# A change to a kernel

A Trainium2 kernel in raw Bass for eight cores. Each change is traced through the code before it is run; then its result is given, and at the end why.

## The inputs

From the reference program:

~~~python
D_MODEL = 1024
BATCH = 16
SEQ = 2048
DEPTH = 4
D_FF = 2816
FFN_RES_WEIGHT = 0.5
CONV_A_CH = 512
CONV_A_WIDTH = 31
CONV_B_CH = 512
CONV_B_WIDTH = 3
NSA_HEADS = 16
NSA_KV_GROUPS = 1
NSA_HEADS_PER_GROUP = NSA_HEADS // NSA_KV_GROUPS
HEAD_DIM = 64
CMP_BLOCK = 32
CMP_STRIDE = 16
CMP_HIDDEN = 128
SLC_BLOCK = 64
SLC_TOPK = 16
WINDOW = 512
Q_BLOCK = 128
POOL_WINDOWS = (2, 4, 8, 16)
POOL_GROUP_CH = 64
POOL_CH = len(POOL_WINDOWS) * POOL_GROUP_CH
REL_BUCKETS = 32
REL_MAX_DIST = 128
DN_ALPHA = (2 * DEPTH) ** 0.25
DN_BETA = (8 * DEPTH) ** -0.25
N_EVEN = (DEPTH + 1) // 2
N_ODD = DEPTH // 2
EVEN_IN = 2 * CONV_A_CH + 3 * CONV_B_CH
EVEN_OUT = CONV_A_CH + CONV_B_CH
NSA_Q = NSA_HEADS * HEAD_DIM
KV_W = NSA_KV_GROUPS * HEAD_DIM
NSA_GATES = 3 * NSA_HEADS
ODD_IN = NSA_Q + 6 * KV_W + NSA_GATES + POOL_CH
ODD_OUT = NSA_Q + POOL_CH
NEG_INF = -1e30
FORCE = 1e30
kernel_name = 'hybrid_conv_nsa_pool_macaron'
def setup_inputs(seed: int = 0) -> dict:
    key = jax.random.key(seed)
    keys = iter(jax.random.split(key, 40))
    def nrm(shape, scale):
        return jax.random.normal(next(keys), shape, jnp.float32) * scale
    D = D_MODEL
    return {
        'x': nrm((BATCH, SEQ, D), 1.0),
        'c': nrm((BATCH, D), 1.0),
        'ada_w': nrm((DEPTH, D, 9 * D), 0.2 * D ** -0.5),
        'ada_b': nrm((DEPTH, 9 * D), 0.02),
        'ln_g': 1.0 + nrm((DEPTH, 3, D), 0.02),
        'ln_b': nrm((DEPTH, 3, D), 0.02),
        'ffn_w_gate': nrm((DEPTH, 2, D, D_FF), D ** -0.5),
        'ffn_w_up': nrm((DEPTH, 2, D, D_FF), D ** -0.5),
        'ffn_w_down': nrm((DEPTH, 2, D_FF, D), DN_BETA * D_FF ** -0.5),
        'ev_w_in': nrm((N_EVEN, D, EVEN_IN), D ** -0.5),
        'ev_conv_a_w': nrm((N_EVEN, CONV_A_WIDTH, CONV_A_CH), CONV_A_WIDTH ** -0.5),
        'ev_conv_a_b': nrm((N_EVEN, CONV_A_CH), 0.02),
        'ev_norm_a_g': 1.0 + nrm((N_EVEN, CONV_A_CH), 0.02),
        'ev_norm_a_b': nrm((N_EVEN, CONV_A_CH), 0.02),
        'ev_conv_b_w': nrm((N_EVEN, CONV_B_WIDTH, CONV_B_CH), CONV_B_WIDTH ** -0.5),
        'ev_w_out': nrm((N_EVEN, EVEN_OUT, D), DN_BETA * EVEN_OUT ** -0.5),
        'od_w_in': nrm((N_ODD, D, ODD_IN), D ** -0.5),
        'od_cmp_pe_k': nrm((N_ODD, CMP_BLOCK, HEAD_DIM), 0.1),
        'od_cmp_pe_v': nrm((N_ODD, CMP_BLOCK, HEAD_DIM), 0.1),
        'od_cmp_w1_k': nrm((N_ODD, CMP_BLOCK * HEAD_DIM, CMP_HIDDEN), (CMP_BLOCK * HEAD_DIM) ** -0.5),
        'od_cmp_w2_k': nrm((N_ODD, CMP_HIDDEN, HEAD_DIM), CMP_HIDDEN ** -0.5),
        'od_cmp_w1_v': nrm((N_ODD, CMP_BLOCK * HEAD_DIM, CMP_HIDDEN), (CMP_BLOCK * HEAD_DIM) ** -0.5),
        'od_cmp_w2_v': nrm((N_ODD, CMP_HIDDEN, HEAD_DIM), CMP_HIDDEN ** -0.5),
        'od_pool_w': nrm((N_ODD, len(POOL_WINDOWS), POOL_GROUP_CH, POOL_GROUP_CH), POOL_GROUP_CH ** -0.5),
        'od_pool_scale': 1.0 + nrm((N_ODD, POOL_CH), 0.1),
        'od_w_out': nrm((N_ODD, ODD_OUT, D), DN_BETA * ODD_OUT ** -0.5),
        'rel_bias': nrm((REL_BUCKETS, NSA_HEADS), 0.5),
    }
~~~

## The kernel

This version passes the check below. Parts that the changes do not touch are left out, as marked.

~~~python
import heapq
import math
import numpy as np
import concourse.bass as bass
import concourse.mybir as mybir
from concourse.bass_utils import run_bass_kernel_spmd
F32 = mybir.dt.float32
BF16 = mybir.dt.bfloat16
AF = mybir.ActivationFunctionType
ALU = mybir.AluOpType
AX = mybir.AxisListType
D = 1024
S = 2048
NT = S // 128
DFF = 2816
NJ = DFF // 128
DEPTH = 4
NST = 3 * DEPTH
# ... lines 19 to 40 left out
        self.eng, self.fns, self.dur, self.prio, self.preds, self.nbytes = eng, fns, dur, prio, preds, nbytes
        self.cost = 1.0
class Prog:
# ... lines 44 to 52 left out
        self.ops = []
# ... lines 54 to 57 left out
        self.psum = nc.alloc_psum_tensor("psum", [128, 4096], F32)
    def _handle(self, space, name, shape, dt, off):
        key = (space, off, tuple(shape), str(dt))
# ... lines 61 to 70 left out
    def tile(self, name, shape, dt, off, space="sb"):
        n = int(np.prod(shape[1:])) * (2 if dt == BF16 else 4)
        h = self._handle(space, name, shape, dt, off)
        lo, hi = off, off + n
        deps, keep = set(), []
        for t in self.live[space]:
            segs, hit = [], False
            for a, b in t.segs:
                if a < hi and lo < b:
                    hit = True
                    if a < lo:
                        segs.append((a, lo))
                    if hi < b:
                        segs.append((hi, b))
                else:
                    segs.append((a, b))
            if hit:
                deps |= t.frontier()
                t.segs = segs
                t.dead = True
            if t.segs:
                keep.append(t)
        t = Tile(h, deps, [(lo, hi)])
        keep.append(t)
        self.live[space] = keep
        return t
# ... lines 97 to 101 left out
    def op(self, eng, dur, fns, r=(), w=(), prio=None, after=(), nbytes=0):
# ... lines 103 to 143 left out
    def dma(self, q, out, in_, nbytes, r=(), w=(), prio=None, after=(), transpose=False, cost=1.0, **kw):
        if transpose:
            f = lambda e: e.dma_start_transpose(out=out, in_=in_)
        else:
            f = lambda e: e.dma_start(out=out, in_=in_, **kw)
        i = self.op(q, 4.1e-6 * nbytes if transpose else 0.0, f, r, w, prio, after, nbytes)
        self.ops[i].cost = cost
        return i
# ... lines 152 to 161 left out
    def schedule(self):
        ops = self.ops
# ... lines 164 to 179 left out
        while True:
# ... lines 181 to 193 left out
            while f and f[0][0] <= best:
                _, i = heapq.heappop(f)
                heapq.heappush(rd, (ops[i].prio, i))
            _, i = heapq.heappop(rd)
# ... lines 198 to 220 left out
    def emit(self):
        nc, ops = self.nc, self.ops
        E = {"pe": nc.tensor, "act": nc.scalar, "dve": nc.vector, "pool": nc.gpsimd, "sp": nc.sync}
        sems, idx = [], {}
        for e in ("pe", "act", "dve", "pool"):
            idx[e] = len(sems)
            sems.append(nc.alloc_semaphore("s_" + e))
        base = {}
        for q, n in self.NSLOT.items():
            base[q] = len(sems)
            for j in range(n):
                sems.append(nc.alloc_semaphore("d_%s%d" % (q, j)))
# ... lines 233 to 235 left out
        last = [None] * n
# ... lines 237 to 239 left out
        for i in self.order:
            o = ops[i]
            e, eng = o.eng, E[o.eng]
# ... lines 243 to 261 left out
            for _, p in need:
                q = ops[p]
                if sn[q.slot] < q.cnt:
                    waits.append((q.slot, q.cnt))
                    np.maximum(sn, q.vc, out=sn)
            for s, c in waits[:0:-1]:
                eng.wait_ge(sems[s], c)
# ... lines 269 to 296 left out
class Ring:
    def __init__(self, P, name, shape, dt, off, n, space="sb"):
        self.P, self.name, self.shape, self.dt, self.n, self.space = P, name, shape, dt, n, space
        size = int(np.prod(shape[1:])) * (2 if dt == BF16 else 4)
        size = (size + 31) // 32 * 32
        self.offs = [off + i * size for i in range(n)] if not isinstance(off, (list, tuple)) else list(off)
        self.n = len(self.offs)
        self.i = 0
    def next(self):
        o = self.offs[self.i]
# ... lines 307 to 312 stand in the diff
            [(1, 0, 0), (1, 0, 1), (1, 2, 0), (1, 2, 1)]]
for _p in range(1, 6):
    for _k in (1, 0, 2):
        MODBANKS.append([(2 * _p + q // 2, _k, q % 2) for q in range(4)])
class Build:
    def __init__(self, stages=NST):
        self.nstages = stages
        nc = self.nc = bass.Bass("TRN2", target_bir_lowering=False)
        self.P = Prog(nc)
        self.inputs()
        self.common()
        self.gate = ()
        self.prologue()
        self.marks = []
        for s in range(stages):
            l, sub = divmod(s, 3)
# ... lines 329 to 338 left out
        return self.nc.dram_tensor(name, list(shape), F32, kind="ExternalInput").ap()
    def dint(self, name, shape, dt=F32):
        return self.P.dram(self.nc.dram_tensor(name, list(shape), dt, kind="Internal").ap())
    def mm(self, mms, r, w, dur=None, prio=None, after=(), part=0):
        if part and len(mms) > part:
            for i in range(0, len(mms), part):
                m = mms[i:i + part]
                self.mm(m, r, w, dur and dur * len(m) / len(mms), prio, after)
            return self.lastpe
        fns = []
        tot = 0.0
        for (o, l, rh, st, sp) in mms:
            fns.append(lambda e, o=o, l=l, rh=rh, st=st, sp=sp: e.matmul(o, l, rh, start=st, stop=sp, skip_group_check=True))
        if dur is None:
            n = 1
            for d in mms[0][2].shape[1:]:
                n *= d
            dur = len(mms) * max((n + 5) / 2400.0, 0.025)
        self.lastpe = self.P.op("pe", dur, fns, r, w, prio, after)
        return self.lastpe
# ... lines 359 to 365 left out
    def tt(self, out, in0, in1, op, r, w, n, eng="dve", rate=None, prio=None):
        rate = rate or (1.06e-3 if eng == "dve" else 2.2e-3)
        return self.P.op(eng, 0.15 + n * rate, lambda e: e.tensor_tensor(out=out, in0=in0, in1=in1, op=op), r, w, prio)
    def ts(self, out, in0, s1, s2, op0, op1, r, w, n, eng="dve", rate=1.06e-3, prio=None):
        if op1 is None:
            f = lambda e: e.tensor_scalar(out=out, in0=in0, scalar1=s1, scalar2=None, op0=op0)
        else:
            f = lambda e: e.tensor_scalar(out=out, in0=in0, scalar1=s1, scalar2=s2, op0=op0, op1=op1)
        return self.P.op(eng, 0.15 + n * rate, f, r, w, prio)
    def stt(self, out, in0, sc, in1, op0, op1, r, w, n, eng="dve", prio=None):
        return self.P.op(eng, 0.16 + n * 1.09e-3 + (1.1e-3 * n if eng == "pool" else 0), lambda e: e.scalar_tensor_tensor(out=out, in0=in0, scalar=sc, in1=in1, op0=op0, op1=op1), r, w, prio)
    def cp(self, out, in_, r, w, n, eng="dve", rate=1.1e-3, prio=None):
        if eng == "act":
            return self.P.op("act", 0.172 + n * 0.833e-3, lambda e: e.copy(out=out, in_=in_), r, w, prio)
        return self.P.op(eng, 0.15 + n * rate, lambda e: e.tensor_copy(out=out, in_=in_), r, w, prio)
    def ms(self, ap, val, w, eng="pool", n=64):
        return self.P.op(eng, 0.1 + n * 1e-3, lambda e: e.memset(ap, val), (), w)
    def bank(self, b, n=1):
        return self.P.tile("ps", (128, 512 * n), F32, b * 2048, "ps")
    def inputs(self):
        d = self.din
        self.x_d = d("x", (2, S, D))
# ... lines 388 to 392 left out
        self.wgu_d = d("wgu", (8, NJ, 128, 2048))
# ... lines 394 to 418 left out
        self.tabM_t = nc.dram_tensor("tabM", [16, 128, 384], BF16, kind="Internal")
        self.tabM = self.P.dram(self.tabM_t.ap())
        self.out = self.P.dram(nc.dram_tensor("out", [2, S, D], F32, kind="ExternalOutput").ap())
# ... lines 422 to 428 stand in the diff
        o = BASE + 161792
        self.xin = Ring(P, "xin", (128, D), F32, o, 3); o += 3 * 4096
        self.zr = Ring(P, "z", (128, D), F32, o, 3); o += 3 * 4096
        self.hbr = Ring(P, "hb", (128, D), BF16, o, 2); o += 2 * 2048
        self.vo = {}
        for n in ("G", "A1", "A0", "lg", "lb"):
            self.vo[n] = o
# ... lines 436 to 440 left out
        self.smtop = o
# ... lines 442 to 461 stand in the diff
        return c
    def mod_g(self, bank, psb):
        ps = psb()
        yield from self.mod_mms(bank, ps)
        c = self.mod_load(bank)
        self.tt(c[:, 0:512], ps[:, 0:512], c[:, 0:512], ALU.add, [ps, c], [c], 512)
# ... lines 468 to 493 stand in the diff
        P.dma("sp", x[0:33, 0:16], self.rbx_d[:, :], 2112, w=[(x, 0)])
        P.dma("sp", x[0:33, 16:400], self.ohp_d[:, :], 50688, w=[(x, 1)])
        for h8 in range(2):
            r = self.xin.next()
            rb = r[0:33, :].rearrange("p (h n) -> p h n", h=8)
            self.cp(rb, x[0:33, h8 * 8:h8 * 8 + 8].unsqueeze(2).to_broadcast([33, 8, 128]), [x], [r], 1024)
            for h in range(0, 8, 2):
                t = self.hbr.next()
                for i in range(2):
                    ps = psb()
                    self.mm([(ps[:, 0:384], rb[:, h + i, :], x[0:33, 16:400], True, True)], [r, x], [ps], dur=0.7)
                    self.cp(t[:, i * 384:(i + 1) * 384], ps[:, 0:384], [ps], [(t, i)], 384, "act")
                h0 = h8 * 8 + h
                P.dma("sp", self.tabM[h0:h0 + 2].rearrange("h p n -> p h n"), t[:, 0:768].rearrange("p (h n) -> p h n", h=2), 128 * 1536,
                      r=[t], w=[(self.tabM, h0)])
        yield
    def prologue(self):
        P = self.P
        cT = self.P.tile("cT", (128, 8, 2), F32, BASE + 59392)
        zpad = P.tile("zpad", (128, 4, 32), BF16, BASE + 59392 + 64)
        P.dma("sp", cT[:], self.cT_d.rearrange("(k p) b -> p k b", p=128), 8192, w=[cT])
        self.ms(self.condT[:], 0.0, [self.condT], "dve")
        self.act(self.condT[:, :, 0:2], cT[:], AF.Silu, [cT], [self.condT], 16)
        self.ms(zpad[:], 0.0, [zpad], "pool", 128)
# ... lines 518 to 545 stand in the diff
            t = self.P.tile("v" + n, (128, D), F32, self.vo[n])
            self.P.dma("sp", t[:], self.vecd[s, ty, b:b + 1, :].to_broadcast([128, D]), 128 * 4096,
                       r=[(self.vecd, (s, ty, 0)), (self.vecd, (s, ty, 1))], w=[t])
            v[n] = t
        return v
    def wo_load(self, s, b, wo, src, n):
        g = self.vecs(s, b, ("G",), (0,))["G"]
        for c in range(n):
# ... lines 554 to 567 stand in the diff
        P = self.P
        gt = b * NT + t
        rows = slice(t * 128, (t + 1) * 128)
        x = self.xin.next()
        src = self.x_d[b, rows, :] if s == 0 else self.xs[b, rows, :]
        P.dma("sp", x[:], src, 128 * 4096, r=[(self.xs, gt)], w=[x])
        z = self.zr.next()
        sm = self.sm.next()
        acc = (lambda k: dict(accum_out=sm[:, k:k + 1])) if norm == "act" else (lambda k: {})
        for h in range(2):
            hs = slice(h * 512, (h + 1) * 512)
# ... lines 579 to 590 left out
        if norm == "act":
# ... lines 592 to 596 left out
            self.tt(sm[:, 2:3], sm[:, 6:7], sm[:, 5:6], ALU.subtract, [(sm, 5), (sm, 6)], [(sm, 1)], 1)
# ... lines 598 to 601 left out
            P.op("dve", 0.2, lambda e: e.bn_aggr(out=sm[:, 0:2], in_=st[:].rearrange("p (a c) -> p a c", a=2)), [st], [(sm, 0)])
            P.op("dve", 0.15, lambda e: e.tensor_scalar_add(out=sm[:, 2:3], in0=sm[:, 1:2], scalar1=EPS), [(sm, 0)], [(sm, 1)])
# ... lines 604 to 614 stand in the diff
                self.stt(hb[:, h], z[:, h], rs, v["A0"][:, h], ALU.mult, ALU.add, [(z, i), (sm, 2), v["A0"]], [(hb, i)], D // parts)
            P.dma("sp", self.hs[(s + 1) % 2][b, rows, :], hb[:], 128 * 2048, r=[hb], w=[(self.hs[(s + 1) % 2], gt)])
        for i, h in enumerate(hf):
            self.stt(x[:, h], x[:, h], rs, v["lb"][:, h], ALU.mult, ALU.add, [(x, i), (sm, 2), v["lb"]], [(x, i)], D // parts)
        if last:
# ... lines 620 to 627 stand in the diff
        P = self.P
        fi = 2 * l + f
# ... lines 630 to 642 stand in the diff
        NA = 18
        wd = None
        for blk in range(4):
            b = blk // 2
            if blk % 2 == 0:
# ... lines 648 to 659 stand in the diff
                if k not in ats:
                    ats[k] = P.tile("act", (128, {0: 12, 12: NA - 12, NA: NJ - NA}[k], 1024), BF16, ACT_O + k * 2048)
                return ats[k], j - k
# ... lines 663 to 670 stand in the diff
                for u in range(2):
                    for q in range(2):
# ... lines 673 to 679 stand in the diff
                    sg = sgr.next()
                    self.act(sg[:], pss[0, q][:], AF.Silu, [pss[0, q]], [sg], 512)
                    self.tt(ta[:, ja, q * 512:(q + 1) * 512], sg[:], pss[1, q][:], ALU.mult, [sg, pss[1, q]], [(ta, (ja, q))], 512)
                if blk == 0 and j in (6, 9, 12, 15):
                    if wd is None:
                        wd = P.tile("wd", (128, NJ, D), BF16, WD_O)
                    c0 = (j - 6) * 2
                    c1 = min(NJ, c0 + 6)
                    P.dma("pool", wd[:, c0:c1, :], self.w_down[l, f, c0 * 128:c1 * 128, :].rearrange("(c p) d -> p c d", p=128),
# ... lines 689 to 702 stand in the diff
                if j >= 1:
                    while mods and next(mods[0], 1) == 1:
                        mods.pop(0)
            for mg in mods:
# ... lines 707 to 713 stand in the diff
                    for c0 in range(0, NJ, 6):
                        c1 = min(NJ, c0 + 6)
                        self.mm([(y[:], at(j)[0][:, at(j)[1], t * 128:(t + 1) * 128], wd[:, j, h * 512:(h + 1) * 512], j == 0, j == NJ - 1) for j in range(c0, c1)],
                                [(at(j)[0], (at(j)[1], t // 4)) for j in range(c0, c1)] + [(wd, c0)], [y])
                    return y
                self.ln_tail(s, b, t0 + t, yfn, v)
    def wcast(self, fi, j):
        if fi < 8 and j < NJ:
            wb = self.wb[fi % 2]
            self.P.dma("pool", wb[j], self.wgu_d[fi, j], 128 * 8192, w=[(wb, j)], after=self.gate)
    def even(self, s, jl):
        P = self.P
        P.boost = 0
        o = BASE
        hTr = Ring(P, "hTe", (128, 8, 512), BF16, o, 2); o += 16384
# ... lines 729 to 766 left out
        for gg in (1, 0, 3, 4, 2):
# ... lines 768 to 774 left out
        for g8 in range(8):
# ... lines 776 to 780 left out
            hT = hTr.next()
# ... lines 782 to 785 left out
            for c in range(4):
                th = Cc = M = CB = None
                for gg in (1, 0, 3, 4, 2):
                    ps = pr.next()
# ... lines 790 to 797 stand in the diff
                    elif gg == 0:
                        self.stt(U[:, c, :], th[:], 1.0, ps[:], ALU.add, ALU.mult, [th, ps], [(U, c)], 512)
                    elif gg == 3:
                        Cc = Ccr.next()
                        self.cp(Cc[:], ps[:], [ps], [Cc], 512, "act")
                    elif gg == 4:
# ... lines 804 to 818 left out
            for sh in range(4):
                c0 = g * 512 + 4 - sh
# ... lines 821 to 844 left out
            for x in range(2):
                pb = yb.next()
# ... lines 847 to 857 left out
            for t in range(4):
                tc = slice(t * 128, (t + 1) * 128)
                def yfn(h):
                    y = yb.next()
                    hs = slice(h * 512, (h + 1) * 512)
# ... lines 863 to 868 left out
    def odd(self, s, jl):
        P = self.P
        win = self.od_w_in[jl]
        o = BASE
# ... lines 873 to 879 stand in the diff
        bP = P.tile("biasP", (128, 4, 4, 128), BF16, o); o += 4096
        bD = P.tile("biasD", (128, 4, 4, 128), BF16, o); o += 4096
        assert o <= BASE + 59392
# ... lines 883 to 888 left out
        c1 = P.tile("c1", (128, 4), F32, o); o += 32
# ... lines 890 to 895 left out
        wg = P.tile("wg", (128, 8, 48), BF16, o); o += 768
# ... lines 897 to 920 left out
        for _ in range(2):
            ks2.append(P.tile("ksT", (128, S), BF16, o)); o += 4096
            kw2.append(P.tile("kwT", (128, S), BF16, o)); o += 4096
            vs2.append(P.tile("vsw", (128, NT, 2, 65), BF16, o)); o += 4160
# ... lines 925 to 927 left out
        for _ in range(2):
            kc2.append([P.tile("kcT", (128, 128), BF16, o + i * 256) for i in range(2)]); o += 512
            vc2.append(P.tile("vcx", (128, 97), BF16, o)); o += 224
# ... lines 931 to 936 left out
        misc1 = Ring(P, "po", (128, 512), F32, [2048 * i for i in (6, 7)], 2, "ps")
        misc4 = Ring(P, "po", (128, 512), F32, [2048 * i for i in (4, 5, 6, 7)], 4, "ps")
        Sr = Ring(P, "pS", (128, 1024), F32, [0, 4096], 2, "ps")
        pvr = Ring(P, "pv", (128, 512), F32, [8192, 10240], 2, "ps")
        col = lambda c0, n: win[:, c0:c0 + n].rearrange("(k p) n -> p k n", p=128)
        for (d0, c0, n) in ((0, 1024, 128), (128, 1152, 64), (192, 1280, 64)):
            P.dma("pool", wA[:, :, d0:d0 + n], col(c0, n), 1024 * n * 4, w=[(wA, d0)])
        for (d0, c0) in ((0, 1216), (64, 1344)):
            P.dma("pool", wV[:, :, d0:d0 + 64], col(c0, 64), 1024 * 256, w=[(wV, d0)])
        P.dma("pool", wu[:], col(1456, 256), 1 << 20, w=[wu])
        def loads1():
# ... lines 948 to 958 left out
            for b in range(2):
                self.ms(uh2[b][:, :, 0, :], 0.0, [(uh2[b], -1)], "dve", 32)
            self.ms(shb[64:96, :], 0.0, [shb], "dve", 64)
            P.dma("pool", shb[64:81, :], self.shiftbig_d[:, :], 16864, w=[shb])
            P.dma("pool", idb[:], self.ident_d[:, :], 65536, w=[idb])
            for b in range(2):
                for i in range(2):
                    self.ms(kc2[b][i][:], 0.0, [(kc2[b][i], 0), (kc2[b][i], 1)], "dve", 40)
# ... lines 967 to 978 stand in the diff
            for b in range(2):
                self.ms(vs2[b][:, :, :, 64:65], 1.0, [(vs2[b], -1)], "pool", 32)
                self.ms(ks2[b][64:96, :], 0.0, [(ks2[b], "x0")], "pool", 2048)
                self.ms(kw2[b][64:128, :], 0.0, [(kw2[b], "x0")], "pool", 2048)
                P.dma("pool", ks2[b][96:128, :], self.bi_d[:, :], 262144, w=[(ks2[b], "x1")])
            self.ms(wbd[:], 0.0, [wbd], "dve", 256)
            for gi in range(4):
                hh, cc = gi % 2, gi // 2
                P.dma("pool", wbd[hh * 64:(hh + 1) * 64, cc, hh * 64:(hh + 1) * 64], self.od_pool_w[jl, gi], 16384, r=[], w=[wbd])
            P.dma("sp", psc[:], self.od_pool_scale[jl], 1024, w=[psc])
            P.dma("sp", cor[:], self.corrw_d[:, :, :], 16384, w=[cor])
        def loads3():
# ... lines 991 to 994 left out
            P.dma("sp", bb[:], self.bbig_d[:, :], 32768, w=[bb], after=g)
            P.dma("sp", idf[:], self.ident_d[:, :], 65536, w=[idf], after=g)
        def w1_piece(i, ring):
            w = ring.next()
            P.dma("pool", w[:], self.od_w1[jl, :, i * 8:(i + 1) * 8, :], 128 * 4096, w=[w])
            return w
        state = {}
# ... lines 1002 to 1008 stand in the diff
            gs = slice(g * 512, (g + 1) * 512)
            for ch in range(2):
                ps = ring.next()
                self.mm([(ps[:], wA[:, k, ch * 128:(ch + 1) * 128], hT[:, k, :], k == 0, k == 7) for k in range(8)], [wA, hT], [ps], part=2)
                if ch == 0:
                    self.cp(kvc[:, gs], ps[:], [ps], [(kvc, g)], 512, prio=len(P.ops) - 600)
# ... lines 1015 to 1018 left out
            for t in range(4):
                self.mm([(ps[:, t * 128:(t + 1) * 128], hT[:, k, t * 128:(t + 1) * 128], wV[:, k, :], k == 0, k == 7) for k in range(8)],
                        [wV, hT], [(ps, t)], dur=8 * 0.06, part=4)
            self.cp(vs[:, g * 4:g * 4 + 4, :, 0:64], ps[:].rearrange("p (t a d) -> p t a d", t=4, a=2), [ps, (vs, -1)], [(vs, g)], 512, prio=len(P.ops) - 600)
            uh = uh2[b]
            ps = ring.next()
            for c in range(2):
                self.mm([(ps[:, c * 32:(c + 1) * 32], wu[:, k, c * 128:(c + 1) * 128], hT[:, k, :].rearrange("p (a t) -> p a t", a=2)[:, :, 240:256], k == 0, k == 7)
                         for k in range(8)], [wu, hT], [(ps, c)], dur=8 * 0.025)
            self.cp(uh[:, :, 2 * g + 1:2 * g + 3, :], ps[:, 0:64].rearrange("p (c a t) -> p c a t", c=2, a=2), [ps], [(uh, g)], 64, prio=len(P.ops) - 600)
# ... lines 1029 to 1036 stand in the diff
                pa, pb = p0[:, 0:128], p1[:, 0:128]
                pr_ = [p0, p1]
            pp = (pa, pb)
            wring = w1r if b else Ring(P, "w1", (128, 8, 128), BF16, list(w1r.offs) + [w1o, w1o + 2048], 4)
            for i in range(4):
                w = w1_piece(i, wring)
                for j in range(2):
                    ms = []
                    for l8 in range(4 * j, 4 * j + 4):
                        l = i * 8 + l8
                        for r in range(2):
                            R = slice(r * 64, (r + 1) * 64)
                            ms.append((pp[r][:, 0:127], w[R, l8, :], kvc[R, l:l + 2017:16], l == 0, l == 31))
                    if b == 0:
                        for l8 in range(4 * j, 4 * j + 4):
                            l = i * 8 + l8
                            for r in range(2):
                                R = slice(r * 64, (r + 1) * 64)
                                ms.append((pp[r][:, 127:128], w[R, l8, :], peT[R, l:l + 1], False, l == 31))
                    self.mm(ms, [w, kvc, peT], pr_, dur=4 * 0.06)
            for r in range(2):
                if b == 0:
                    self.cp(c1[:, r:r + 1], pp[r][:, 127:128], pr_, [(c1, r)], 1)
                xh, th, hd = xhr.next(), thr.next(), hid.next()
                self.ts(xh[:, 0:127], pp[r][:, 0:127], c1[:, r:r + 1], None, ALU.add, None, pr_ + [(c1, r)], [xh], 127)
                self.act(th[:, 0:127], xh[:, 0:127], AF.Tanh, [xh], [th], 127, scale=0.5)
                self.stt(hd[:, 0:127], th[:, 0:127], 1.0, xh[:, 0:127], ALU.add, ALU.mult, [th, xh], [hd], 127)
                po = ring.next()
                if r == 0:
                    self.mm([(po[0:64, 0:127], w2k[:], hd[:, 0:127], True, True)], [w2k, hd], [po])
                    for x in kc:
                        self.ts(x[0:64, 0:127], po[0:64, 0:127], 0.5, None, ALU.mult, None, [po], [(x, 0)], 127)
                else:
                    self.mm([(po[0:127, 0:64], hd[:, 0:127], w2v[:], True, True)], [w2v, hd], [po])
                    self.ts(vc[0:127, 0:64], po[0:127, 0:64], 0.5, None, ALU.mult, None, [po], [(vc, 0)], 64)
        def qgroup(b, gr, slot, ring):
            if ("hT", b, gr // 2) not in state:
                hT = hTr.next()
                self.load_hT(s, b, gr // 2 * 4, 4, hT[:], hT)
                state["hT", b, gr // 2] = hT
            hT = state["hT", b, gr // 2]
            c0 = (gr % 2) * 256
            cs = slice(c0, c0 + 256)
            q = qt[slot]
            if gr < 4 and slot in dirty:
                dirty.remove(slot)
                self.ms(q[96:128], 0.0, [(q, 0), (q, 1), (q, "s0"), (q, "s1")], "dve", 1100)
# ... lines 1084 to 1091 stand in the diff
                        self.act(qo, qi, AF.Copy, [ps], [(q, c // 4)], 512, scale=0.125, prio=len(P.ops) - 600)
                    else:
                        self.ts(qo, qi, 0.125, None, ALU.mult, None, [ps], [(q, c // 4)], 512, prio=len(P.ops) - 600)
            ps = ring.next()
# ... lines 1096 to 1148 left out
        def evac_fn(b, Q, st, v, need_q):
            AHEAD = 600
            def evac(br, qb, hg, po, pv):
                half, par = divmod(hg, 2)
                hs = slice(4 * half, 4 * half + 4)
# ... lines 1154 to 1159 left out
                pb = len(P.ops) - AHEAD
# ... lines 1161 to 1195 left out
                def yfn(h):
                    yh = misc1.next()
                    hs = slice(h * 512, (h + 1) * 512)
                    for c0 in range(0, 10, 2):
                        self.mm([(yh[:], y[:, c, qs] if c < 2 else oc[:, c - 2, :], wo[:, (c + 8) % 10, hs], c == 0, c == 9) for c in range(c0, c0 + 2)],
                                [y, oc, wo], [yh])
                    return yh
                self.ln_tail(s, b, qb, yfn, v, "dve", 600, 2, True)
# ... lines 1204 to 1209 stand in the diff
        def attention(b, v):
            ks, kw, vs, kc, vc = ks2[b], kw2[b], vs2[b], kc2[b], vc2[b]
# ... lines 1212 to 1236 left out
            LOOK, AHEAD = 2, 600
            def begin(qb):
                st[qb] = dict(acc=self.zr.next(), ih=ihr.next() if qb >= 8 else None)
            def emit_S(si):
# ... lines 1241 to 1247 left out
                ms = []
                for p, (hg, kb, first, last) in enumerate(parts):
                    half, par = divmod(hg, 2)
                    hs = slice(4 * half, 4 * half + 4)
# ... lines 1252 to 1282 left out
            for si, (br, qb, parts) in enumerate(steps):
# ... lines 1284 to 1291 left out
                for p, (hg, kb, first, last) in enumerate(parts):
# ... lines 1293 to 1298 left out
                    self.mm([(pv[:, i, :], pt[:, p * 512 + i * 128:p * 512 + (i + 1) * 128], vap, first and i == 0, last and i == 3)
                             for i in range(4)], [pt] + vr, [po], dur=4 * (nv + 5) / 2400.0, prio=len(P.ops) - AHEAD)
                    if last:
                        evac(br, qb, hg, po, pv)
        for g in (1, 2, 3, 0):
# ... lines 1304 to 1318 stand in the diff
    large = 16 + (np.log(nf / np.float32(16)) / np.float32(math.log(128 / 16)) * np.float32(16)).astype(np.int32)
    return np.where(n < 16, n, np.minimum(large, 31))
def struct_consts():
# ... lines 1322 to 1336 left out
    jl = np.arange(128)[:, None]
# ... lines 1338 to 1348 left out
        for sp in range(64):
# ... lines 1350 to 1375 left out
def make_in_maps(inputs, ncores=8):
# ... lines 1377 to 1383 left out
    for bank, chunks in enumerate(MODBANKS):
        for q, (s, kind, hf) in enumerate(chunks):
            l, sub = divmod(s, 3)
# ... lines 1387 to 1407 left out
    col = lambda a: f(a).reshape(2, 4, 128).transpose(0, 2, 1)
# ... lines 1409 to 1437 left out
~~~

## The check

Each version is built for the chip and then run in the instruction-level simulator with its race detector on. The run must end, and the outputs must be finite and agree with the reference within bounds. A version can fail by a data race, a semaphore race, a deadlock, NaN or inf, wrong values, a read of memory that it has not written, or a refusal by the build. The simulator fills memory that was never written with NaN and refuses most reads of bytes that still belong to an earlier tile. The race detector takes semaphore waits and drains, with what follows from them, as order. Queue order serves between TensorE's matmuls and transposes, except in the row-tile case below; on another engine it does not order a compute instruction's write after an earlier compute instruction's read, whatever the distance. It also counts as data races, when nothing orders them, two engines on one PSUM bank and 32-partition quadrant, reads included; two matmuls from different row tiles of one tiling mode into one bank and quadrant; and two Pool instructions in which different Q7 cores both read or both write the same 16 partitions, the cores being counted from each operand's start partition. A wait on an engine's compute instruction covers its earlier compute instructions. Most reads of SBUF or PSUM bytes last written under another tensor's name are refused, padding included.

## Change 1, to the kernel above

~~~diff
--- before.py
+++ after.py
@@ -307,6 +307,7 @@
         self.i = (self.i + 1) % self.n
         return self.P.tile(self.name, self.shape, self.dt, o, self.space)
 BASE = 16512
+ACT_O, WD_O = BASE + 59392, BASE + 59392 + 45056
 TOP = 229344
 MODBANKS = [[(0, 0, 0), (0, 0, 1), (0, 1, 0), (0, 1, 1)],
             [(1, 1, 0), (1, 1, 1), (0, 2, 0), (0, 2, 1)],
@@ -422,7 +423,7 @@
         self.xs = self.dint("xs", (2, S, D))
         self.hs = [self.dint("hs%d" % i, (2, S, D), BF16) for i in range(2)]
         self.wb = [self.dint("wb%d" % i, (NJ, 128, 2048), BF16) for i in range(2)]
-        self.vecd = self.dint("vecd", (NST, 3, 2, D))
+        self.vecd = self.dint("vecd", (NST, 5, 2, D))
         self.ustk = self.dint("ustk", (2, 512, 32 + S), BF16)
     def common(self):
         P = self.P
@@ -442,20 +443,20 @@
         assert o <= TOP, o
         self.ms(self.mh[:, 0:1], -0.5, [self.mh], "dve")
         self.wa = Ring(P, "wa", (128, 4, 512), BF16, BASE + 149504, 3)
-    def mod_mms(self, bank, ps):
+    def mod_mms(self, bank, ps, ring=None):
         for k in range(8):
-            wa = self.wa.next()
+            wa = (ring or self.wa).next()
             self.P.dma("pool", wa[:], self.ada_p[bank, k].rearrange("p (q n) -> p q n", q=4), 128 * 8192, w=[wa], after=self.gate)
             self.mm([(ps[q * 32:(q + 1) * 32, :], self.condT[:, k, :], wa[:, q, :], k == 0, k == 7) for q in range(4)],
                     [wa, self.condT], [ps], dur=0.26)
             yield
-    def vec_store(self, t, c0, bank, kinds):
+    def vec_store(self, t, c0, bank, kinds, ty=None):
         for q, (s, kind, hf) in enumerate(MODBANKS[bank]):
             if s >= NST or kind not in kinds:
                 continue
-            ty = (2, 1, 0)[kind]
-            self.P.dma("sp", self.vecd[s, ty, :, hf * 512:(hf + 1) * 512], t[q * 32:q * 32 + 2, c0:c0 + 512], 4096,
-                       r=[t], w=[(self.vecd, (s, ty, hf))])
+            y = (2, 1, 0)[kind] if ty is None else ty
+            self.P.dma("sp", self.vecd[s, y, :, hf * 512:(hf + 1) * 512], t[q * 32:q * 32 + 2, c0:c0 + 512], 4096,
+                       r=[t], w=[(self.vecd, (s, y, hf))])
     def mod_load(self, bank):
         c = self.xin.next()
         self.P.dma("sp", c[:], self.modc[bank], 128 * 4096, w=[c])
@@ -468,26 +469,43 @@
         self.stt(c[:, 0:512], c[:, 0:512], 1.0, c[:, 512:1024], ALU.add, ALU.mult, [c], [c], 512)
         self.vec_store(c, 0, bank, (2,))
         yield
-    def mod_sc(self, bank, psb, mixed=False):
-        n = 64 if mixed else 128
-        z = self.zr.next()
+    def mod_scale(self, bank, psb, z, mixed=False):
         ps = psb()
         yield from self.mod_mms(bank, ps)
         c = self.mod_load(bank)
         self.tt(z[:, 0:512], ps[:, 0:512], c[:, 0:512], ALU.add, [ps, c], [z], 512)
-        self.stt(c[:, 512:1024], z[:, 0:512], 1.0, c[:, 512:1024], ALU.add, ALU.mult, [z, c], [c], 512)
+        self.ts(z[:, 0:512], z[:, 0:512], 1.0, None, ALU.add, None, [z], [z], 512)
+        self.tt(c[:, 512:1024], z[:, 0:512], c[:, 512:1024], ALU.mult, [z, c], [c], 512)
         self.vec_store(c, 512, bank, (1, 2))
+        if mixed:
+            self.vec_store(z, 0, bank, (1,), 3)
         yield
+    def mod_shift(self, bank, psb, z, mixed=False):
+        n = 64 if mixed else 128
         ps = psb()
-        yield from self.mod_mms(bank + 1, ps)
-        c = self.mod_load(bank + 1)
+        yield from self.mod_mms(bank, ps)
+        c = self.mod_load(bank)
         self.tt(z[:, 512:1024], ps[:, 0:512], c[:, 0:512], ALU.add, [ps, c], [z], 512)
-        self.stt(c[0:n, 512:1024], z[0:n, 0:512], 1.0, c[0:n, 512:1024], ALU.add, ALU.mult, [z, c], [c], 512)
+        if mixed:
+            self.vec_store(z, 512, bank, (0,), 4)
+        self.tt(c[0:n, 512:1024], z[0:n, 0:512], c[0:n, 512:1024], ALU.mult, [z, c], [c], 512)
         self.tt(c[0:n, 512:1024], z[0:n, 512:1024], c[0:n, 512:1024], ALU.add, [z, c], [c], 512)
         if mixed:
             self.stt(c[64:128, 512:1024], z[64:128, 512:1024], 1.0, c[64:128, 512:1024], ALU.add, ALU.mult, [z, c], [c], 512)
-        self.vec_store(c, 512, bank + 1, (0, 2))
+        self.vec_store(c, 512, bank, (0, 2))
         yield
+    def mod_sc(self, bank, psb):
+        z = self.zr.next()
+        yield from self.mod_scale(bank, psb, z)
+        yield from self.mod_shift(bank + 1, psb, z)
+    def mod_first(self, psb):
+        yield from self.mod_scale(1, psb, self.zr.next(), True)
+    def mod_second(self, psb):
+        z = self.zr.next()
+        self.ms(z[:, 0:512], 0.0, [z], "dve", 512)
+        for hf in range(2):
+            self.P.dma("sp", z[hf * 32:hf * 32 + 2, 0:512], self.vecd[1, 3, :, hf * 512:(hf + 1) * 512], 4096, r=[(self.vecd, (1, 3, hf))], w=[z])
+        yield from self.mod_shift(2, psb, z, True)
     def tables(self, psb):
         P = self.P
         x = self.xin.next()
@@ -518,28 +536,36 @@
         for b in range(2):
             P.dma("sp", self.ustk[b, :, 0:32].rearrange("(c p) t -> p c t", p=128), zpad[:], 32768, r=[zpad], w=[(self.ustk, (b, -1))])
         ps = self.bank(4)
-        for _ in self.mod_mms(0, ps):
-            pass
+        marks = []
+        for _ in self.mod_mms(0, ps, Ring(P, "wa0", (128, 4, 512), BF16, WD_O, 8)):
+            marks.append(self.lastpe)
+        self.gate = (marks[3],)
+        self.late = (marks[5],)
         c = self.mod_load(0)
         self.tt(c[:, 0:512], ps[:, 0:512], c[:, 0:512], ALU.add, [ps, c], [c], 512)
         self.tt(c[:, 0:512], c[:, 0:512], c[:, 512:1024], ALU.add, [c], [c], 512)
         self.vec_store(c, 0, 0, (0, 1))
-    def init_vecs(self, b, offs):
+    def init_vecs(self, s, b, types, offs):
         v = {}
-        for n, ty, o in zip(("A1", "A0"), (1, 2), offs):
+        for n, ty, o in zip(("A1", "A0"), types, offs):
             t = self.P.tile("i" + n, (128, D), F32, o)
-            self.P.dma("sp", t[:], self.vecd[0, ty, b:b + 1, :].to_broadcast([128, D]), 128 * 4096,
-                       r=[(self.vecd, (0, ty, 0)), (self.vecd, (0, ty, 1))], w=[t], after=self.gate)
+            self.P.dma("sp", t[:], self.vecd[s, ty, b:b + 1, :].to_broadcast([128, D]), 128 * 4096,
+                       r=[(self.vecd, (s, ty, 0)), (self.vecd, (s, ty, 1))], w=[t], after=self.gate)
             v[n] = t
         return v
-    def init_h(self, b, t, v):
+    def init_h(self, s, b, t, v, xr=None, hr=None, eng="dve"):
         P = self.P
-        x = self.xin.next()
-        P.dma("sp", x[:], self.x_d[b, t * 128:(t + 1) * 128, :], 128 * 4096, w=[x], after=self.gate)
-        hb = self.hbr.next()
-        self.tt(x[:], x[:], v["A1"][:], ALU.mult, [x, v["A1"]], [x], 1024)
-        self.tt(hb[:], x[:], v["A0"][:], ALU.add, [x, v["A0"]], [hb], 1024)
-        P.dma("sp", self.hs[0][b, t * 128:(t + 1) * 128, :], hb[:], 128 * 2048, r=[hb], w=[(self.hs[0], b * NT + t)])
+        x = (xr or self.xin).next()
+        g = b * NT + t
+        rows = slice(t * 128, (t + 1) * 128)
+        if s == 0:
+            P.dma("sp", x[:], self.x_d[b, rows, :], 128 * 4096, w=[x], after=self.gate)
+        else:
+            P.dma("sp", x[:], self.xs[b, rows, :], 128 * 4096, r=[(self.xs, g)], w=[x], after=self.gate)
+        hb = (hr or self.hbr).next()
+        self.tt(x[:], x[:], v["A1"][:], ALU.mult, [x, v["A1"]], [x], 1024, eng)
+        self.tt(hb[:], x[:], v["A0"][:], ALU.add, [x, v["A0"]], [hb], 1024, eng)
+        P.dma("sp", self.hs[s][b, rows, :], hb[:], 128 * 2048, r=[hb], w=[(self.hs[s], g)])
     def vecs(self, s, b, names, types):
         v = {}
         for n, ty in zip(names, types):
@@ -554,14 +580,14 @@
             x = self.xin.next()
             self.P.dma("sp", x[:], src[c * 128:(c + 1) * 128, :], 128 * 4096, w=[x])
             self.tt(wo[:, c, :], x[:], g[:], ALU.mult, [x, g], [(wo, c)], 1024, "pool")
-    def ln_vecs(self, s, b, gate=True):
+    def ln_vecs(self, s, b, gate=True, nxt=True):
         v = self.vecs(s, b, ("G",), (0,)) if gate else {}
-        if s + 1 < self.nstages:
+        if s + 1 < self.nstages and nxt:
             v.update(self.vecs(s + 1, b, ("A1", "A0"), (1, 2)))
         l, sub = divmod(s, 3)
         for n, src in (("lg", self.ln_g), ("lb", self.ln_b)):
             t = self.P.tile("v" + n, (128, D), F32, self.vo[n])
-            self.P.dma("sp", t[:], src[l, sub:sub + 1, :].to_broadcast([128, D]), 128 * 4096, w=[t])
+            self.P.dma("sp", t[:], src[l, sub:sub + 1, :].to_broadcast([128, D]), 128 * 4096, w=[t], after=self.gate if s == 0 else ())
             v[n] = t
         return v
     def ln_tail(self, s, b, t, yfn, v, norm="act", ahead=60, parts=1, folded=False):
@@ -604,11 +630,12 @@
         P.op("pool", 0.6, lambda e: e.tensor_tensor(out=sm[:, 3:4], in0=sm[:, 2:3], in1=self.mh[:, 0:1], op=ALU.pow), [(sm, 1), self.mh], [(sm, 2)])
         mu, rs = sm[:, 0:1], sm[:, 3:4]
         last = s == self.nstages - 1
-        hb = None if last else self.hbr.next()
+        noh = last or "A1" not in v
+        hb = None if noh else self.hbr.next()
         hf = [slice(i * D // parts, (i + 1) * D // parts) for i in range(parts)]
         for i, h in enumerate(hf):
             self.stt(x[:, h], z[:, h], mu, v["lg"][:, h], ALU.subtract, ALU.mult, [z, (sm, 0), v["lg"]], [(x, i)], D // parts)
-        if not last:
+        if not noh:
             for i, h in enumerate(hf):
                 self.stt(z[:, h], z[:, h], mu, v["A1"][:, h], ALU.subtract, ALU.mult, [z, (sm, 0), v["A1"]], [(z, i)], D // parts)
             for i, h in enumerate(hf):
@@ -620,8 +647,12 @@
             P.dma("sp", self.out[b, rows, :], x[:], 128 * 4096, r=[x], w=[(self.out, gt)])
         else:
             P.dma("sp", self.xs[b, rows, :], x[:], 128 * 4096, r=[x], w=[(self.xs, gt)])
-    def load_hT(self, s, b, t0, n, dst, key=None):
+    def load_hT(self, s, b, t0, n, dst, key=None, step=None):
         H = self.hs[s % 2]
+        if step:
+            for i in range(0, n, step):
+                self.load_hT(s, b, t0 + i, step, dst[:, :, i * 128:(i + step) * 128], (key[0], (key[1], i)))
+            return
         self.P.dma("sp", dst, H[b, t0 * 128:(t0 + n) * 128, :], n * 128 * 2048,
                    r=[(H, b * NT + t) for t in range(t0, t0 + n)], w=[key], transpose=True)
     def ffn(self, s, l, f):
@@ -630,13 +661,12 @@
         hTr = Ring(P, "hT", (128, 8, 1024), BF16, BASE, 2)
         wgr = Ring(P, "wgu", (128, 2, 8, 128), BF16, BASE + 32768, 5)
         sgr = Ring(P, "sg", (128, 512), F32, BASE + 53248, 3)
-        ACT_O, WD_O = BASE + 59392, BASE + 59392 + 45056
         gub = Ring(P, "gu", (128, 512), F32, [0, 2048, 4096, 6144], 4, "ps")
         yb = Ring(P, "y", (128, 512), F32, [8192 + 2048 * i for i in range(4)], 4, "ps")
         wb = self.wb[fi % 2]
         yn = lambda: yb.next()
-        plan = {0: [[self.mod_sc(1, yn, True)], [self.tables(yn)], [self.mod_sc(3, yn)], []],
-                2: [[self.mod_g(5, yn)], [self.mod_sc(6, yn)], [self.mod_g(8, yn)], []],
+        plan = {0: [[self.mod_first(yn)], [], [self.mod_second(yn), self.mod_sc(3, yn)], []],
+                2: [[self.mod_g(5, yn)], [], [self.mod_sc(6, yn)], [self.mod_g(8, yn), self.tables(yn)]],
                 3: [[], [self.mod_sc(9, yn)], [self.mod_g(11, yn)], []],
                 5: [[], [self.mod_sc(12, yn)], [self.mod_g(14, yn)], []],
                 6: [[], [self.mod_sc(15, yn)], [self.mod_g(17, yn)], []]}.get(s, [[], [], [], []])
@@ -648,12 +678,16 @@
                 v = None
             t0 = (blk % 2) * 8
             if s == 0 and blk == 0:
-                v0 = self.init_vecs(0, (self.vo["A1"], self.vo["A0"]))
+                v0 = self.init_vecs(0, 0, (1, 2), (self.vo["A1"], self.vo["A0"]))
+                xr = Ring(P, "x0", (128, D), F32, ACT_O + 24576, 5)
+                hr = Ring(P, "h0", (128, D), BF16, WD_O + 32768, 4)
                 for t in range(8):
-                    self.init_h(0, t, v0)
+                    self.init_h(0, 0, t, v0, xr, hr, "pool" if t % 4 == 1 else "dve")
             hT = hTr.next()
             for q in range(2):
-                self.load_hT(s, b, t0 + 4 * q, 4, hT[:, :, q * 512:(q + 1) * 512], (hT, q))
+                self.load_hT(s, b, t0 + 4 * q, 4, hT[:, :, q * 512:(q + 1) * 512], (hT, q), 1 if s + blk == 0 else 4)
+                if s + blk + q == 0:
+                    late = [self.late] * 2 + [(len(P.ops) - 1,)] * 3
             ats = {}
             def at(j):
                 k = 0 if j < 12 else 12 if j < NA else NA
@@ -663,8 +697,11 @@
             mods = list(plan[blk])
             for j in range(NJ):
                 wg = wgr.next()
-                if s == 0:
-                    P.dma("pool", wg[:], self.wgu_d[fi, j].rearrange("p (u k n) -> p u k n", u=2, k=8), 128 * 8192, w=[wg])
+                if s == 0 or fi == 1 and blk < 2:
+                    P.dma("pool", wg[:], self.wgu_d[fi, j].rearrange("p (u k n) -> p u k n", u=2, k=8), 128 * 8192, w=[wg],
+                          after=late[j] if s + blk == 0 and j < 5 else ())
+                    if fi and blk:
+                        P.dma("sp", wb[j].rearrange("p (u k n) -> p u k n", u=2, k=8), wg[:], 128 * 4096, r=[wg], w=[(wb, j)])
                 else:
                     P.dma("sp", wg[:], wb[j].rearrange("p (u k n) -> p u k n", u=2, k=8), 128 * 4096, r=[(wb, j)], w=[wg])
                 pss = {}
@@ -673,7 +710,7 @@
                         ps = gub.next()
                         pss[u, q] = ps
                         i = self.mm([(ps[:], wg[:, u, k, :], hT[:, k, q * 512:(q + 1) * 512], k == 0, k == 7) for k in range(8)],
-                                    [wg, (hT, q)], [ps])
+                                    [wg] + [(hT, (q, x)) for x in ((0, 1, 2, 3) if s + blk == 0 else (0,))], [ps])
                 self.gate = (i,)
                 ta, ja = at(j)
                 for q in range(2):
@@ -689,14 +726,16 @@
                           (c1 - c0) * 128 * 4096, w=[(wd, c0)], after=self.gate)
                 if s == 0:
                     if blk == 0 and 8 <= j < 16:
-                        self.init_h(0, j, v0)
+                        self.init_h(0, 0, j, v0)
                     if blk == 1 and j < 16:
                         if j == 0:
-                            v0 = self.init_vecs(1, (ACT_O + NA * 2048, ACT_O + NA * 2048 + 4096))
-                        self.init_h(1, j, v0)
-                    if blk >= 2 and j % 4 == 0:
-                        self.wcast(1, (blk - 2) * 6 + j // 4)
-                elif blk >= 1 and j % 3 == 0 and (s + 1) % 3 != 1:
+                            v0 = self.init_vecs(0, 1, (1, 2), (ACT_O + NA * 2048, ACT_O + NA * 2048 + 4096))
+                        self.init_h(0, 1, j, v0)
+                    if blk == 3 and j < 16 and self.nstages > 1:
+                        if j == 0:
+                            v0 = self.init_vecs(1, 0, (3, 4), (ACT_O + NA * 2048, ACT_O + NA * 2048 + 4096))
+                        self.init_h(1, 0, j, v0)
+                elif blk >= 1 and j % 3 == 0 and ((s + 1) % 3 != 1 or s == 6):
                     self.wcast(fi + 1, (blk - 1) * 8 + j // 3)
                 elif blk >= 2 and j % 4 == 0:
                     self.wcast(fi + 1, (blk - 2) * 6 + j // 4)
@@ -707,7 +746,7 @@
                 for _ in mg:
                     pass
             if v is None:
-                v = self.ln_vecs(s, b)
+                v = self.ln_vecs(s, b, nxt=s + b > 0)
             for t in range(8):
                 def yfn(h):
                     y = yb.next()
@@ -790,8 +829,6 @@
                     n0 = gg * 512 + c * 128
                     i = self.mm([(ps[:], win[:, k, n0:n0 + 128], hT[:, k, :], k == 0, k == 7) for k in range(8)], [(win, gg), hT], [ps])
                     self.gate = (i,)
-                    if gg == 1 and g8 >= 1 and c in (0, 2):
-                        self.wcast(4 * jl + 1, 12 + (g8 - 1) * 2 + c // 2)
                     if gg == 1:
                         th = thr.next()
                         self.act(th[:], ps[:], AF.Tanh, [ps], [th], 512, scale=0.5)
@@ -873,7 +910,8 @@
         wA = P.tile("wA", (128, 8, 256), BF16, o); o += 4096
         wV = P.tile("wV", (128, 8, 128), BF16, o); o += 2048
         hTr = Ring(P, "hTo", (128, 8, 512), BF16, o, 2); o += 16384
-        wq = P.tile("wq", (128, 8, 1024), BF16, o); o += 16384
+        hT0 = Ring(P, "hTq", (128, 8, 512), BF16, o, 2)
+        wqo = o; o += 16384
         wu = P.tile("wu", (128, 8, 256), BF16, o); o += 4096
         w1r = Ring(P, "w1", (128, 8, 128), BF16, o, 2); o += 4096
         kvc = P.tile("kvcT", (128, S), BF16, o); o += 4096
@@ -967,12 +1005,14 @@
                 self.ms(vc2[b][:, 0:64], 0.0, [(vc2[b], 0)], "pool", 97)
                 self.ms(vc2[b][:, 64:65], 1.0, [(vc2[b], 0)], "pool", 1)
                 P.dma("pool", vc2[b][:, 65:97], self.ov_d[:, :], 16384, w=[(vc2[b], 0)])
-            P.dma("pool", wq[:], col(0, 1024), 1 << 22, w=[wq])
             for t, off in ((bD, 127), (bP, 255)):
                 for hg in range(4):
                     h0 = 8 * (hg // 2) + (hg % 2)
                     P.dma("sp", t[:, hg, :, :], self.skew(off + h0 * 49152, 383, 128), 262144 * 2, r=[self.tabM], w=[(t, hg)])
         def loads2():
+            wq = state["wq"] = P.tile("wq", (128, 8, 1024), BF16, wqo)
+            for c in range(0, 1024, 256):
+                P.dma("pool", wq[:, :, c:c + 256], col(c, 256), 1 << 20, w=[(wq, c)])
             P.dma("pool", wg[:], col(1408, 48), 196608, w=[wg])
             self.cp(qt[1][64:96], qt[0][64:96], [(qt[0], "x")], [(qt[1], "x")], 4096, rate=0.3e-3)
             self.ms(qt[1][96:128], 0.0, [(qt[1], "s0"), (qt[1], "s1")], "dve", 1100)
@@ -1002,7 +1042,7 @@
         dirty = set()
         def kv(b, g, ring):
             ks, kw, vs = ks2[b], kw2[b], vs2[b]
-            hT = hTr.next()
+            hT = (hT0 if b == 0 and g in (1, 2) else hTr).next()
             self.load_hT(s, b, g * 4, 4, hT[:], hT)
             if g == 0:
                 state["hT", b, g] = hT
@@ -1029,8 +1069,8 @@
         def compress(b, ring):
             kc, vc = kc2[b], vc2[b]
             if ring is misc1:
-                ph = Sr.next()
-                pa, pb = ph[:, 0:128], ph[:, 512:640]
+                ph = ring.next()
+                pa, pb = ph[:, 0:128], ph[:, 256:384]
                 pr_ = [ph]
             else:
                 p0, p1 = ring.next(), ring.next()
@@ -1084,8 +1124,8 @@
             for c in range(0, 8, 2):
                 ps = ring.next()
                 for c2 in range(2):
-                    self.mm([(ps[:, c2 * 256:(c2 + 1) * 256], wq[:, k, (c + c2) * 128:(c + c2 + 1) * 128], hT[:, k, cs], k == 0, k == 7) for k in range(8)],
-                            [wq, hT], [(ps, c2)], part=4)
+                    self.mm([(ps[:, c2 * 256:(c2 + 1) * 256], state["wq"][:, k, (c + c2) * 128:(c + c2 + 1) * 128], hT[:, k, cs], k == 0, k == 7) for k in range(8)],
+                            [(state["wq"], c // 2 * 256), hT], [(ps, c2)], part=4)
                 for r in range(2):
                     qo, qi = q[0:64, r, c:c + 2, :], ps[r * 64:(r + 1) * 64].rearrange("p (c n) -> p c n", c=2)
                     if r == 0:
@@ -1204,6 +1244,8 @@
                 if b == 0 and qb < 10:
                     self.gate = (self.lastpe,)
                     self.wcast(4 * jl + 3, 12 + qb)
+                if b == 0 and qb == 14:
+                    compress(1, misc1)
                 if b == 0 and qb in (7, 9, 11, 13):
                     kv(1, {7: 1, 9: 2, 11: 3, 13: 0}[qb], misc1)
             return evac
@@ -1304,15 +1346,14 @@
             kv(0, g, misc4)
             if g == 1:
                 loads1()
-        loads2()
+            if g == 2:
+                loads2()
         compress(0, misc4)
         for b in range(2):
             if b:
                 self.wo_load(s, 1, wo, self.od_w_out[jl], 10)
             v = self.ln_vecs(s, b, False)
             attention(b, v)
-            if b == 0:
-                compress(1, misc1)
 def t5_bucket_np(dist):
     n = np.maximum(dist, 0)
     nf = np.maximum(n, 1).astype(np.float32)
~~~

### Trace

1. Hunks in order.
- `ACT_O, WD_O` become globals: 75904 and 120960.
- `vecd` grows from 3 to 5 types.
- `mod_mms` takes a ring; `vec_store` takes a type override.
- `mod_sc` splits into `mod_scale` and `mod_shift`; `mod_first` stores type 3, `mod_second` reloads it and stores type 4.
- Prologue: ring `wa0` of 8 at `WD_O`; `gate` and `late` set from matmul marks.
- `init_vecs` and `init_h` take a stage, rings and an engine.
- `ln_vecs` gets `nxt`; `ln_tail` skips `hb` without `A1`.
- `load_hT` gets `step` and nested keys.
- `ffn`: new `plan`, rings `x0` and `h0`, `wb` for `fi == 1` filled from `wg`, `hs[1]` of batch 0 built in block 3, new `wcast` condition.
- `even`: the `wcast` calls are removed.
- `odd`: ring `hT0` over the `wq` bytes; `wq` loads in four pieces in `loads2`, now called at `g == 2`.
- `compress` with `misc1`: `ph = ring.next()`, `pa, pb = ph[:, 0:128], ph[:, 256:384]`; the call moves to `qb == 14`.

2. SBUF offsets. `wa0` is 8 × 4096 bytes, `WD_O` to `WD_O + 32768`. `h0` follows, 4 × 2048, up to `WD_O + 40960`. The `wa` ring starts at `BASE + 149504` = `WD_O + 45056`, so there is no contact. `x0` runs from `ACT_O + 24576` over 20480 bytes to `ACT_O + 45056` = `WD_O`. These are the bytes of the `act` tiles with `k = 12` and `k = 18`, created at `j = 12` and `j = 18`, after the eight `init_h` calls; `tile()` does `deps |= t.frontier()` on overlap. `wd` is created at `j == 6` over `wa0` and `h0` in the same way. The overlaps are ordered by that line.

3. Modulation vectors. `mod_first` runs bank 1, `[(1,1,0),(1,1,1),(0,2,0),(0,2,1)]`. `z` becomes bias plus product plus 1, and `c = z * c` equals the old `stt`. Type 3 takes rows 0:2 and 32:34, that is 1 + scale of stage 1. The gate of stage 0 (kind 2, type 0) is stored in block 0, before `ln_vecs(0, 0)` reads `G`. `mod_second` zeroes `z[:, 0:512]`, reloads those four rows, and runs bank 2 in block 2. Types 1 and 2 of stage 1 are first needed by `ln_vecs(0, 1, nxt=True)`, called after `for mg in mods` drains block 2. Types 3 and 4 are read in block 3. Each read follows its write in program order and carries its `(s, ty, hf)` key.

4. Do the long-lived `z` tiles survive? In block 2 `mod_second` ends before `mod_sc(3)` starts, and `ln_tail` takes `zr` slots only after the mods drain. `c` comes from `xin` and is used up before the next `yield`. No ring wraps over a live tile.

5. `hs[1]` for batch 0. With `nxt = s + b > 0` false, `noh` holds and no `hb` is written. Block 3 runs `init_h(1, 0, j)` for `j = 0..15`, reading `xs` under `(self.xs, g)`, written in blocks 0 and 1. It computes `x * (1 + scale) + shift`, which equals `(z - mu) * rs * A1 + A0` up to rounding. All 16 row tiles are covered. The vectors sit at `ACT_O + NA * 2048`, taken over by `act` at `j = 18`, after the last use at `j = 15`.

6. `load_hT` keys. With step 4 the one piece writes `(hT, (q, 0))`; with step 1 four pieces write `(hT, (q, 0..3))`. The matmul reads the same key sets. `late` has five entries for `j < 5`, all earlier ops, so no cycle forms.

7. Coverage of `wb`, with `fi = 2l + f`. For `fi = 1` (`s = 2`), blocks 0 and 1 load from `wgu_d`, block 1 stores all 22 `wb[j]`, blocks 2 and 3 read them. For `s = 2, 5, 8` the first `elif` gives indices 0..23, cut at 22. `s = 3` and `s = 9` give 0..11, and `odd` adds `12 + qb` for 12..21 with `fi = 3, 7`. `s = 6` now takes the first branch and casts all of `fi = 5`, replacing the calls removed from `even`. Every chunk has a writer.

8. `tables` moves to block 3 of `s = 2`; `tabM` is first read in `loads1` at `s = 4`, later in program order.

9. `hT0` and `wq`. The loop order is `g = 1, 2, 3, 0`. `g = 1` and `g = 2` take the two `hT0` slots, 16384 bytes at `wqo`. `loads2` creates `wq` after `kv(0, 2)`, inheriting both frontiers. `state["hT", b, 0]` comes from `hTr`. In `qgroup`, `c = 0, 2, 4, 6` gives keys 0, 256, 512, 768 and columns `c * 128` to `(c + 2) * 128`, the same ranges the DMAs write. This closes.

10. `compress(1, misc1)`: banks. Before, `ph = Sr.next()` was `(128, 1024)` fp32, two banks, and `ph[:, 512:640]` began at byte 2048, the second bank. Now `ph` is a `misc1` tile, `(128, 512)` fp32, exactly bank 6 or 7. `pa` lies at bytes 0..511 and `pb` at bytes 1024..1535 of that one bank. Both outputs `pp[r][:, 0:127]` span 128 partitions, all four quadrants.

11. Row tiles. The matmuls are `(pp[r][:, 0:127], w[R, l8, :], kvc[R, l:l + 2017:16], l == 0, l == 31)` with `R = slice(r * 64, (r + 1) * 64)`. The Trainium skill, "TensorE: Matmul & The Clock Gate", takes the row position from the operands' start partition: `r = 0` is row tile 0, `r = 1` is row tile 64. For `i = 0, j = 0` the list is (l=0, r=0), (l=0, r=1), (l=1, r=0) and so on to (l=31, r=1) at `i = 3, j = 1`. Each group of eight goes out as one `self.mm` with no `part`, so one op. The printed wait lines of `emit` work per op; the lines that issue `fns` are left out. The Trainium skill, "PSUM — Partial Sum Buffer", states that different row tiles may not access one bank at once and that software must synchronise them. The check refuses queue order across row tiles of one tiling mode in one bank and quadrant. The second matmul of this call therefore conflicts with the first.

12. Written-bits in the same bank. (l=0, r=0) with `start` sets the bits of columns 0..126. (l=0, r=1) also has `start`, which clears the bits of the whole bank on all four quadrants. (l=1, r=0) then overwrites, and the `l = 0` term of the key compression for batch 1 is lost. That gives wrong values, but one instruction after the conflict of step 11, and visible only at the output.

13. Placement of the call. `kv(1, ...)` runs at `qb = 7, 9, 11, 13`, so `kvc` is complete by `qb == 14`. After `ph`, `po = ring.next()` for `r = 0` takes the other bank; for `r = 1` it returns to the bank of `ph` after the `ts` that reads `pb`, ordered by the frontier. The lines around this `evac` branch are left out.

14. Weighing. Steps 2 to 9 close, nothing printed gives the build cause to refuse, and `skip_group_check=True` is passed to every matmul. Two faults are certain on every schedule, both in `compress(1, misc1)` at stage 4. The row-tile conflict in one bank and quadrant comes first, at the second matmul; the lost term follows it. The run should stop on a data race.

Verdict before the run: it fails with a data race (chance of passing: 3 in 100).

### Result

The version failed with a data race.

~~~text
PsumBankConflict: PSUM bank conflict (core 0): PE WRITE(psum) and the earlier PE WRITE(psum) both use PSUM bank 6, partitions 0-31, and nothing orders them: the earlier instruction is PE instruction #22255 and engine PE is only synchronized with PE instructions through #22222. PSUM collision: two Tensor Engine matmuls from different row tiles (stationary operands at SBUF partitions 0 and 64, tiling mode 64x128) write the same PSUM bank quadrant (partitions 0-127 and 0-127) without ordering. The PE array runs different row tiles of one tiling mode concurrently; on trn2 this is NRT error 1004 (PSUM_COLLISION) at 4 or more fp32 columns per matmul and silently wrong sums at 1-2 columns.
Prior Instruction I-31038 :  PE Matmult wait:S[s_dve]>=3390 out=[dt.float32@psum_set+3072:[[4096, 128], [1, 127]]] in=[dt.bfloat16@kvcT_100_134_set:[[2048, 64], [16, 127]], dt.bfloat16@w1_139_173_set:[[1024, 64], [1, 128]]] start_tensor_calc=True stop_tensor_calc=False tile_size=(64, 128) tile_position=(0, 0) 
Current Instruction I-31039 :  PE Matmult out=[dt.float32@psum_set+3328:[[4096, 128], [1, 127]]] in=[dt.bfloat16@kvcT_100_134_set+131072:[[2048, 64], [16, 127]], dt.bfloat16@w1_139_173_set+65536:[[1024, 64], [1, 128]]] start_tensor_calc=True stop_tensor_calc=False tile_size=(64, 128) tile_position=(64, 0) 
~~~

## Trying a fix

Step 11 of the trace found this. Instructions I-31038 and I-31039, tile positions (0, 0) and (64, 0), write psum_set+3072 and +3328 in PSUM bank 6: the `pa` and `pb` slices of `ph`. PE is synchronized only through #22222, before #22255. Each row half needs its own bank.

~~~diff
--- before.py
+++ after.py
@@ -1069,12 +1069,7 @@
         def compress(b, ring):
             kc, vc = kc2[b], vc2[b]
-            if ring is misc1:
-                ph = ring.next()
-                pa, pb = ph[:, 0:128], ph[:, 256:384]
-                pr_ = [ph]
-            else:
-                p0, p1 = ring.next(), ring.next()
-                pa, pb = p0[:, 0:128], p1[:, 0:128]
-                pr_ = [p0, p1]
+            p0, p1 = ring.next(), ring.next()
+            pa, pb = p0[:, 0:128], p1[:, 0:128]
+            pr_ = [p0, p1]
             pp = (pa, pb)
             wring = w1r if b else Ring(P, "w1", (128, 8, 128), BF16, list(w1r.offs) + [w1o, w1o + 2048], 4)
@@ -1097,7 +1092,7 @@
             for r in range(2):
                 if b == 0:
-                    self.cp(c1[:, r:r + 1], pp[r][:, 127:128], pr_, [(c1, r)], 1)
+                    self.cp(c1[:, r:r + 1], pp[r][:, 127:128], [pr_[r]], [(c1, r)], 1)
                 xh, th, hd = xhr.next(), thr.next(), hid.next()
-                self.ts(xh[:, 0:127], pp[r][:, 0:127], c1[:, r:r + 1], None, ALU.add, None, pr_ + [(c1, r)], [xh], 127)
+                self.ts(xh[:, 0:127], pp[r][:, 0:127], c1[:, r:r + 1], None, ALU.add, None, [pr_[r], (c1, r)], [xh], 127)
                 self.act(th[:, 0:127], xh[:, 0:127], AF.Tanh, [xh], [th], 127, scale=0.5)
                 self.stt(hd[:, 0:127], th[:, 0:127], 1.0, xh[:, 0:127], ALU.add, ALU.mult, [th, xh], [hd], 127)
~~~

The two row halves now accumulate in banks 6 and 7, so neither the collision nor the cleared bits of step 12 remain. `misc1` has only two slots: `po` for `r == 0` replaces `p0` after its reader, and `r == 1` then names only the live `p1`. The final `po` follows that read. A later fault of the moved call, in left-out attention lines, may still be hidden, but a pass is likely. Chance of passing: 82 in 100.

The patched version passed the check.

The run confirms that separate banks cure the fault, on the simulator and not on a chip, and that the moved call hides no further fault the check sees. The call at `qb == 14` stays. The patch gives up the single-tile layout: batch 1's compression now fills both `misc1` slots while it accumulates. No run tested the narrowed reads `[pr_[r]]` alone. That they are needed rests on left-out lines of `op`.

## Why change 1 failed

The rule, on which the message and the Trainium skill, "PSUM — Partial Sum Buffer", agree: different row tiles of one tiling mode may not write one bank and quadrant unsynchronised. At 127 columns a chip would raise error 1004 (not run). The alternating matmul list also stands in the passing kernel. There the tile from `Sr.next()` spanned two banks, and `ph[:, 512:640]` began in the second.

The trace in hindsight. Steps 10 and 11 decided it. The message settles "bank 6 or 7" as bank 6, and shows for step 11's left-out issue lines that the second matmul carries no wait. Step 12's lost `l = 0` term follows from the skill's rule but was never observed; the patched version removes its cause too. Steps 7 and 8 rested on the left-out stage dispatch, step 13 on the left-out `evac` lines, and step 14's "every matmul" on the printed `mm` alone. The patched version keeps the lines of steps 2 to 9 unchanged.

To carry over. When a change moves two matmul outputs into a smaller PSUM tile, compute the bank of each from its byte offset. If the outputs share a partition quadrant, and either their operands start at different SBUF partitions in one tiling mode with nothing but queue order between the two, or both groups carry a start flag while open together, separate banks remove the fault. In one bank and quadrant, row tiles of one tiling mode need a wait or an explicit drain between them, and groups open together need disjoint columns and either a start flag only on the first matmul issued there or, on trn2, a VectorE memset of the region to 0 first and no start flag on any matmul.
